# A change to a kernel

A Trainium2 kernel in Tile. Each change is traced through the code before it is run; then its result is given, and at the end why.

## The inputs

From the reference program:

~~~python
D_MODEL = 1024
BATCH = 1
SEQ = 512
DEPTH = 2
GRID_W = 64
CTX_LEN = 256
N_MIXERS = 3
N_POOL_LAYERS = len(range(0, DEPTH, N_MIXERS))
N_DIFF_LAYERS = len(range(1, DEPTH, N_MIXERS))
N_NAT_LAYERS = len(range(2, DEPTH, N_MIXERS))
D_FF = ((8 * D_MODEL // 3 + 255) // 256) * 256
N_MOD = 9
POOL_WINDOWS = (2, 4, 8, 16)
POOL_GROUPS = len(POOL_WINDOWS)
POOL_GW = D_MODEL // POOL_GROUPS
DIFF_HEADS = 8
DIFF_HD = D_MODEL // DIFF_HEADS // 2
NAT_HEADS = 16
NAT_HD = D_MODEL // NAT_HEADS
NAT_WIN_ROWS = 8
NAT_WIN_COLS = 16
ROPE_THETA = 10000.0
Q_BLOCK = 128
NORM_EPS = 1e-6
kernel_name = 'hybrid_pool_diffattn_natten_macaron_dit'
_drawn_inputs = setup_inputs
def setup_inputs(seed: int = 0) -> dict:
    key = jax.random.key(seed)
    ks = jax.random.split(key, 24)
    D = D_MODEL
    def nrm(k, shape, std):
        return jax.random.normal(k, shape, jnp.float32) * std
    return {
        'x': nrm(ks[0], (BATCH, SEQ, D), 1.0),
        'c': nrm(ks[1], (BATCH, D), 1.0),
        'ctx': nrm(ks[2], (BATCH, CTX_LEN, D), 1.0),
        'c_ctx': nrm(ks[3], (D,), 1.0),
        'ada_w': nrm(ks[4], (DEPTH, D, N_MOD * D), 0.5 * D ** -0.5),
        'ada_b': nrm(ks[5], (DEPTH, N_MOD * D), 0.01),
        'norm_g': 1.0 + nrm(ks[6], (DEPTH, 3, D), 0.1),
        'ffn_w_in': nrm(ks[7], (DEPTH, 2, D, 2 * D_FF), D ** -0.5),
        'ffn_w_out': nrm(ks[8], (DEPTH, 2, D_FF, D), D_FF ** -0.5),
        'pool_w': nrm(ks[9], (N_POOL_LAYERS, POOL_GROUPS, POOL_GW, POOL_GW), POOL_GW ** -0.5),
        'pool_scale': 1.0 + nrm(ks[10], (N_POOL_LAYERS, D), 0.1),
        'diff_w_qkv': nrm(ks[11], (N_DIFF_LAYERS, D, 3 * D), D ** -0.5),
        'diff_lam': nrm(ks[12], (N_DIFF_LAYERS, 4, DIFF_HD), 0.1),
        'diff_subln_g': 1.0 + nrm(ks[13], (N_DIFF_LAYERS, 2 * DIFF_HD), 0.1),
        'diff_w_o': nrm(ks[14], (N_DIFF_LAYERS, D, D), D ** -0.5),
        'nat_w_qkv': nrm(ks[15], (N_NAT_LAYERS, D, 3 * D), D ** -0.5),
        'nat_b_qkv': nrm(ks[16], (N_NAT_LAYERS, 3 * D), 0.01),
        'nat_rpb': nrm(ks[17], (N_NAT_LAYERS, NAT_HEADS, 2 * NAT_WIN_ROWS - 1, 2 * NAT_WIN_COLS - 1), 0.1),
        'nat_w_o': nrm(ks[18], (N_NAT_LAYERS, D, D), D ** -0.5),
        'nat_b_o': nrm(ks[19], (N_NAT_LAYERS, D), 0.01),
        'final_g': 1.0 + nrm(ks[20], (D,), 0.1),
    }
def setup_inputs(seed=0):
    import zlib
    import numpy as np
    out = dict(_drawn_inputs(seed))
    spreads = {}
    factors = {'ada_b': 3.593, 'diff_lam': 4.199, 'diff_subln_g': 2.956}
    for name, (base, spread) in spreads.items():
        noise = np.random.default_rng([zlib.crc32(name.encode()), seed]).standard_normal(out[name].shape)
        drawn = base * np.exp(spread * noise) if base else spread * noise
        out[name] = __import__('jax').numpy.asarray(drawn.astype(out[name].dtype))
    for name, factor in factors.items():
        out[name] = (out[name] * factor).astype(out[name].dtype)
    return out
~~~

## The kernel

This version passes the check below. Parts that the changes do not touch are left out, as marked.

~~~python
import math
from collections import deque
from contextlib import ExitStack
import numpy as np
import concourse.bass as bass
import concourse.tile as tile
from concourse import mybir
from concourse.masks import make_identity
from concourse._compat import with_exitstack
F32 = mybir.dt.float32
F32R = mybir.dt.float32r
AF = mybir.ActivationFunctionType
ALU = mybir.AluOpType
AX = mybir.AxisListType
PSUM = bass.MemoryType.PSUM
P = 128
D = 1024
KD = D // P
NL = 512
NC = 256
DFF = 2816
NF = DFF // P
NB = NF // 2
HEADS = 8
EPS = 1e-6
WINDOWS = (2, 4, 8, 16)
LAM_INIT = 0.8 - 0.6 * math.exp(-0.3 * 1)
PAD = 8
AHEAD = 6
RAW_AHEAD = 4
ADA_POOL = 5
WO1 = 6
class Half:
    def __init__(self, name, n, segs):
        self.name, self.n, self.segs = name, n, segs
        self.acc = None
        self.rstd = None
@with_exitstack
def dit_kernel(ctx: ExitStack, tc: tile.TileContext, a: dict, out: bass.AP):
    nc = tc.nc
    base = ctx.enter_context(tc.tile_pool(name="base", bufs=1))
    wp = ctx.enter_context(tc.tile_pool(name="wp", bufs=2))
    ident = base.tile([P, P], F32, name="ident")
    make_identity(nc, ident)
    ones = base.tile([P, P], F32, name="ones")
    nc.gpsimd.memset(ones, 1.0)
    eps_t = base.tile([P, 1], F32, name="eps_t")
    nc.gpsimd.memset(eps_t, EPS)
    xl = base.tile([P, KD, NL], F32, name="xl")
    xc = base.tile([P, KD, NC], F32, name="xc")
    H768 = [Half("a", 384, [(xl, 0, 384, 0, 0)]), Half("b", 384, [(xl, 384, 128, 0, 0), (xc, 0, 256, 1, 128)])]
    H512 = [Half("c", 256, [(xl, 0, 256, 0, 0)]), Half("d", 256, [(xl, 256, 256, 0, 0)])]
    def hn_tile(dt=F32R):
        return base.tile([P, NL + NC], dt, name="hn", tag="hn", bufs=16)
    mT = [base.tile([P, 9, KD, 2], F32, name=f"mT{l}") for l in range(2)]
    gsT = [base.tile([P, 3, KD, 2], F32, name=f"gsT{l}") for l in range(2)]
    vecT = base.tile([P, 81], F32, name="vecT")
    abT = base.tile([P, 2, 72], F32, name="abT")
    sT = base.tile([P, KD, 32], F32, name="sT")
    lam_neg = base.tile([P, 1], F32, name="lam_neg")
    subg = base.tile([P, 1], F32, name="subg")
    V_G, V_FIN, V_PS, V_SUB = 16, 64, 72, 80
    corr_cols = {}
    corr = base.tile([P, 32], F32, name="corr")
    col = 0
    for w in WINDOWS:
        left = [w / (w // 2 + t) for t in range(w // 2)]
        right = [w / (w - 1 - i) for i in range(w // 2 - 1)]
        corr_cols[w] = (col, len(left), col + len(left), len(right))
        for v in left + right:
            nc.gpsimd.memset(corr[:, col:col + 1], float(v))
            col += 1
    raw_jobs, raw_tiles, raw_left = [], {}, {}
    items, item_of, split = [], {}, {}
    state = {"raw": 0, "item": 0}
    scope = {}
    RING, RAWS = 8, {False: 3, True: 3}
    def raw_job(dma, small=False):
        raw_jobs.append((dma, small))
        raw_left[len(raw_jobs) - 1] = 0
        return len(raw_jobs) - 1
    def add_item(key, raws, fn, needs=None):
        for r in raws:
            raw_left[r] += 1
        item_of[key] = len(items)
        items.append((raws, fn, needs))
    def issue_raw(upto, must=False):
        while state["raw"] < min(upto, len(raw_jobs)):
            r = state["raw"]
            dma, small = raw_jobs[r]
            room = sum(1 for q in raw_tiles if raw_jobs[q][1] == small) < RAWS[small]
            if not room or (small and "wrs" not in scope):
                assert not must
                return
            if small:
                t = scope["wrs"].tile([P, 512], F32, name="wrs", tag="wrs", bufs=RAWS[True])
            else:
                t = wp.tile([P, 1024], F32, name="wraw", tag="wraw", bufs=RAWS[False])
# ... lines 99 to 101 left out
    def issue(upto):
        while state["item"] < min(upto, len(items)):
            n = state["item"]
            raws, fn, needs = items[n]
            if len(split) >= RING or (needs and needs not in scope):
                return
            state["item"] += 1
            issue_raw(max(raws) + 1, must=True)
            src = fn([raw_tiles[r] for r in raws])
            hi = wp.tile([P, 512], F32R, name="whi", tag="whi", bufs=RING)
            lo = wp.tile([P, 512], F32R, name="wlo", tag="wlo", bufs=RING)
# ... lines 113 to 115 left out
            for r in raws:
                raw_left[r] -= 1
                if raw_left[r] == 0:
                    del raw_tiles[r]
            for m in range(n + 1, min(n + 1 + RAW_AHEAD, len(items))):
                issue_raw(max(items[m][0]) + 1)
    def weights(key, keep=False, ahead=AHEAD):
        n = item_of[key]
        issue(n + 1 + ahead)
        return split[n] if keep else split.pop(n)
    def half(m):
        return lambda raws: raws[0][:, m * 512:(m + 1) * 512]
    def stemp():
        return scope["ws"].tile([P, 512], F32, name="ws", tag="ws", bufs=3)
    sums = {}
    def pre(c, which):
        def f(raws):
            g, u = raws[0], raws[1]
            g0, g1, u0, u1 = g[:, 0:512], g[:, 512:1024], u[:, 0:512], u[:, 512:1024]
            if which == "S1":
                return sums.pop((c, "S1"))
            t = stemp()
            if which == "S2":
                s1 = stemp()
                nc.gpsimd.tensor_add(s1, u0, u1)
                sums[(c, "S1")] = s1
                nc.gpsimd.tensor_sub(t, s1, g0)
                sums[(c, "S2")] = t
                return t
            if which == "S3":
                nc.gpsimd.tensor_sub(t, g0, u0)
                return t
            nc.gpsimd.tensor_sub(t, g1, sums.pop((c, "S2")))
            return t
# ... lines 150 to 154 left out
        def load(c):
            for s in range(2):
                c0 = s * DFF + c * P
                raws[(c, s)] = raw_job(lambda t, c0=c0: nc.sync.dma_start(
                    t.rearrange("p (k f) -> p k f", k=KD), w[:, :, c0:c0 + P]))
        def product(c, names):
            for n in names:
                key = ("in", l, which, c, n)
                if n[0] == "A":
                    add_item(key, [raws[(c, int(n[1]) - 1)]], half(int(n[2]) - 1))
                else:
                    add_item(key, [raws[(c, 0)], raws[(c, 1)]], pre((l, which, c), n), "ws")
        def outs(b):
            for q in range(4):
                r = raw_job(lambda t, q=q: nc.sync.dma_start(t.rearrange("p (n e) -> p n e", n=2),
                                                             wo_[:, b, :, q * 256:(q + 1) * 256]), True)
                add_item(("out", l, which, b, q), [r], half(0), "wrs")
# ... lines 172 to 189 left out
    def plan_cols(key, w, rows):
        for m in range(0, rows, 4):
            r = raw_job(lambda t, m=m: nc.sync.dma_start(
                t[:, 0:256 * min(4, rows - m)].rearrange("p (k f) -> p k f", f=256), w[:, m:min(m + 4, rows)]))
            for e in range(min(4, rows - m) // 2):
                add_item(key + (m // 2 + e,), [r], half(e))
    def plan_qk(h):
        w = a["diff_w_qkv"][0].rearrange("(k p) f -> p k f", p=P)
        for s in range(2):
            c0 = s * D + h * P
            r = raw_job(lambda t, c0=c0: nc.sync.dma_start(t.rearrange("p (k f) -> p k f", k=KD),
                                                           w[:, :, c0:c0 + P]))
            for e in range(2):
                add_item(("qk", h, s, e), [r], half(e))
    PROD = {"A11": "B11", "A12": "B21", "S2": "T2", "S3": "T3", "S1": "T1", "S4": "B22", "A22": "T4"}
    ORDER = ["A11", "A12", "S2", "S3", "S1", "S4", "A22"]
    LAST = ["A11", "A12", "S2", "S3", "A22", "S1", "S4"]
    PLAIN = ["A11", "A21", "A12", "A22"]
    Y_AT = {2: 6}
# ... lines 209 to 217 left out
        else:
            plan_cols(("v", m), wqkv[:, :, 2 * D + m * 256:2 * D + (m + 1) * 256], KD)
    wo_rows = a["diff_w_o"][0].rearrange("(k p) f -> p k f", p=P)
    for s in range(4):
        plan_cols(("wo1", s), wo_rows[:, 0:WO1, s * 256:(s + 1) * 256], WO1)
    for s in range(4):
        plan_cols(("wo2", s), wo_rows[:, WO1:HEADS, s * 256:(s + 1) * 256], HEADS - WO1)
    plan_ffn(1, 1)
    bg = deque()
    def drain(n):
        for _ in range(n):
            if bg:
                bg.popleft()()
    def drain_all():
        while bg:
            bg.popleft()()
    ada_list = [(0, v) for v in (2, 4, 3, 5, 7, 6, 8)] + [(1, v) for v in (1, 0, 2, 4, 3, 5, 7, 6, 8)]
    ada_state = {"dma": 0, "mm": 0}
    def derive_gs(l, i, ks):
        g0 = V_G + (l * 3 + i) * KD
        for cond in range(2):
            nc.vector.scalar_tensor_tensor(gsT[l][:, i, ks, cond], mT[l][:, 3 * i + 1, ks, cond], 1.0,
                                           vecT[:, g0:g0 + KD][:, ks], op0=ALU.add, op1=ALU.mult)
    def derive(l, v):
        m = mT[l]
        if v in (1, 4, 7):
            derive_gs(l, v // 3, slice(0, KD))
        elif v in (2, 8):
            nc.vector.tensor_scalar_mul(m[:, v], m[:, v], 0.5)
        elif v == 5 and l == 0:
            for cond in range(2):
                nc.vector.tensor_mul(m[:, v, :, cond], m[:, v, :, cond], vecT[:, V_PS:V_PS + KD])
    def ada_finish(l, v, ev, bank):
        tr = bank("ada_tr")
        for t in range(2):
            nc.tensor.transpose(tr[:, t * P:(t + 1) * P], ev[:, t * P:(t + 1) * P], ident)
        for t in range(2):
            src = tr[:, t * P:(t + 1) * P].rearrange("p (j x) -> p j x", x=32)[:, :, 0:2]
            dst = mT[l][:, v].rearrange("p (j t) c -> p t j c", t=2)[:, t]
            b = abT[:, l, v * KD:(v + 1) * KD].rearrange("p (j t) -> p t j", t=2)[:, t]
            nc.vector.tensor_tensor(dst, src, b.unsqueeze(2).to_broadcast([P, 4, 2]), op=ALU.add)
        derive(l, v)
    class Ada:
        def __init__(self, fp, bank):
            self.fp, self.bank = fp, bank
            self.ps = None
            self.raw = {}
            self.pending = None
            self.total = len(ada_list) * KD
        def load(self, upto):
            while ada_state["dma"] < min(upto, self.total):
                n = ada_state["dma"]
                l, v = ada_list[n // KD]
                k = n % KD
                t = self.fp.tile([P, D], F32, name="araw", tag="araw", bufs=2)
                nc.sync.dma_start(t, a["ada_w"][l, k * P:(k + 1) * P, v * D:(v + 1) * D])
                self.raw[n] = t
                ada_state["dma"] += 1
        def tick(self, count):
            for _ in range(count):
                n = ada_state["mm"]
                if n >= self.total:
                    self.flush()
                    break
                self.load(n + 2)
                k = n % KD
                if k == 0:
                    self.ps = self.bank("ada_ps")
                raw = self.raw.pop(n)
                for j in range(4):
                    nc.tensor.matmul(self.ps[32 * j:32 * (j + 1), 0:256], sT[:, k, :], raw[:, j * 256:(j + 1) * 256],
                                     start=(k == 0), stop=(k == KD - 1), tile_position=(0, 32 * j))
                ada_state["mm"] += 1
                self.load(n + 3)
                if k == 1:
                    self.flush()
                if k == KD - 1:
                    ev = tmp(self.fp)
                    nc.vector.tensor_copy(ev[:, 0:256], self.ps[:, 0:256])
                    self.pending = (n // KD, ev)
        def require(self, l, *vs):
            for v in vs:
                n = ada_list.index((l, v))
                while ada_state["mm"] < (n + 1) * KD:
                    self.tick(1)
                if self.pending is not None and self.pending[0] == n:
                    self.flush()
        def align(self):
            while ada_state["mm"] % KD:
                self.tick(1)
            self.flush()
        def flush(self):
            if self.pending is not None:
                m, ev = self.pending
                self.pending = None
                ada_finish(*ada_list[m], ev, self.bank)
    def tmp(pool, dt=F32):
        return pool.tile([P, 384], dt, name="tmp", tag="tmp", bufs=10)
    def squares(h, k, dst):
        for x, c0, n, _, off in h.segs:
            nc.scalar.activation(dst[:, off:off + n], x[:, k, c0:c0 + n], AF.Square)
    def norm_square(pool, h, k, eng):
        if k == 0:
            h.acc = [base.tile([P, 384], F32, name="acc", tag="acc", bufs=2)[:, :h.n]]
            squares(h, k, h.acc[0])
        else:
            dst = tmp(pool)[:, :h.n]
            squares(h, k, dst)
            if k == KD - 1:
                h.acc.append(dst)
            else:
                eng.tensor_add(h.acc[0], h.acc[0], dst)
    def rstd_of(pool, st, nb, count):
        rs = pool.tile([P, 8], F32, name="rs", tag="rs", bufs=2)[:, :nb]
        nc.scalar.activation(rs, st, AF.Sqrt, scale=1.0 / count, bias=eps_t)
        nc.vector.reciprocal(rs, rs)
        return rs
    def token_sums(ps, col, acc):
        for b in range(acc[0].shape[-1] // P):
            for n, t in enumerate(acc):
                nc.tensor.matmul(ps[:, col + b:col + b + 1], t[:, b * P:(b + 1) * P], ones[:, 0:1],
                                 start=(n == 0), stop=(n == len(acc) - 1))
    def diagonal(diag, rs, nb):
        nc.vector.tensor_mul(diag[:, 0:nb * P].rearrange("p (b n) -> p b n", n=P),
                             ident.unsqueeze(1).to_broadcast([P, nb, P]),
                             rs.unsqueeze(2).to_broadcast([P, nb, P]))
    def spread(diag, ps, nb):
        nc.tensor.matmul(ps[:, 0:nb * P], ones, diag[:, 0:nb * P], start=True, stop=True)
    def stat_steps(pool, bank, h, keep=True):
        nb = h.n // P
        st_ = {}
        def sums():
            st_["ps"] = bank("st")
            token_sums(st_["ps"], 400, h.acc)
            rs = rstd_of(pool, st_["ps"][:, 400:400 + nb], nb, D)
            st_["diag"] = tmp(pool)
            diagonal(st_["diag"], rs, nb)
        def out_():
            ps = st_["ps"]
            spread(st_["diag"], ps, nb)
            h.rstd = ps[:, 0:h.n]
            if keep:
                t = tmp(pool)[:, :h.n]
                nc.scalar.copy(t, h.rstd)
                h.rstd = t
        return sums, out_
    def norm_stat(pool, bank, h, keep=True):
        for f in stat_steps(pool, bank, h, keep):
            f()
    def scaled(pool, h, k, l, i, dst):
        for x, c0, n, cond, off in h.segs:
            nc.vector.scalar_tensor_tensor(dst[:, off:off + n], x[:, k, c0:c0 + n], gsT[l][:, i, k, cond:cond + 1],
                                           h.rstd[:, off:off + n], op0=ALU.mult, op1=ALU.mult)
    def modulated(pool, h, k, l, i, t):
        scaled(pool, h, k, l, i, t)
        for _, _, n, cond, off in h.segs:
            nc.scalar.activation(t[:, off:off + n], t[:, off:off + n], AF.Identity,
                                 bias=mT[l][:, 3 * i, k, cond:cond + 1])
    def split_into(dst, src, eng=None):
        nc.scalar.copy(dst[0], src)
        (eng or nc.vector).tensor_sub(dst[1], src, dst[0].bitcast(F32))
    def direct(pool, h, k, l, i, place, t=None):
        t = tmp(pool)[:, :h.n] if t is None else t
        scaled(pool, h, k, l, i, t)
        for seg in h.segs:
            _, _, n, cond, off = seg
            shifted(place(seg), t[:, off:off + n], mT[l][:, 3 * i, k, cond:cond + 1])
    def shifted(dst, t, sh):
        nc.scalar.activation(dst[0], t, AF.Identity, bias=sh)
        nc.vector.scalar_tensor_tensor(dst[1], t, sh, dst[0].bitcast(F32), op0=ALU.add, op1=ALU.subtract)
    def mm3(ps, whi, wlo, hi, lo, start, stop):
        nc.tensor.matmul(ps, whi, hi, start=start, stop=False)
        nc.tensor.matmul(ps, whi, lo, start=False, stop=False)
        nc.tensor.matmul(ps, wlo, hi, start=False, stop=stop)
    class FFN:
        def __init__(self, l, which, halves, fp, bank, ada=None, rate=0, spare=()):
            self.l, self.which, self.halves = l, which, halves
            self.n = halves[0].n
            self.fp, self.bank, self.ada, self.rate = fp, bank, ada, rate
            self.i = 0 if which == 0 else 2
            self.gate_v = 2 if which == 0 else 8
            self.h, self.forms, self.acc = {}, {}, {}
            self.whole, self.pair, self.spare = {}, {}, list(spare)
        def form_tiles(self, j, names):
            for pair, own in ((("B11", "B21"), True), (("B22", "T3"), True), (("T1", "T2"), False)):
                if pair[0] not in names:
                    continue
                for part in range(2):
                    if own:
                        t = hn_tile()
                    else:
                        t = self.fp.tile([P, NL + NC], F32R, name="hn2", tag="hn2", bufs=12)
                    for m, f in enumerate(pair):
                        self.forms.setdefault((f, j), []).append(t[:, m * 384:m * 384 + self.n])
            if "T4" in names:
                if j % 2 == 0:
                    self.t4 = [self.fp.tile([P, NL + NC], F32R, name="hn2", tag="hn2", bufs=12) for _ in range(2)]
                self.forms[("T4", j)] = [t[:, (j % 2) * 384:(j % 2) * 384 + self.n] for t in self.t4]
        def first_half(self, k):
# ... lines 417 to 422 left out
            if j == 3:
                if self.spare:
                    self.whole[k] = self.spare.pop(0)
                elif k < 4:
                    self.whole[k] = base.tile([P, 384], F32, name="acc", tag="acc", bufs=2)[:, :self.n]
# ... lines 428 to 431 left out
        def pair_mod(self, j, pool=None):
            fp, (ha, hb), l, i = self.fp, self.halves, self.l, self.i
            t = (pool or fp).tile([P, 792], F32, name="h_hi", tag="h_hi", bufs=2)
            b12, b22 = t[:, 0:self.n], t[:, 396:396 + self.n]
            modulated(fp, hb, j, l, i, b12)
            modulated(fp, hb, j + 4, l, i, b22)
            if j not in self.whole:
                for k in (j, j + 4):
                    self.whole[k] = tmp(fp)[:, :self.n]
                    modulated(fp, ha, k, l, i, self.whole[k])
            self.pair[j] = (b12, b22)
        def pair_first(self, j, plain=False):
            F = self.forms
# ... lines 445 to 457 left out
        def pair_rest(self, j):
            t2, t21 = self.whole.pop(j), self.whole.pop(j + 4)
            nc.gpsimd.tensor_sub(t21, t2, t21)
            split_into(self.forms[("T2", j)], t2)
            split_into(self.forms[("T4", j)], t21)
        def ps_tile(self):
            return self.bank("prod")[:, :self.n]
        def product(self, c, name, ps=None, ks=range(4)):
            ps = self.ps_tile() if ps is None else ps
            key = ("in", self.l, self.which, c, name)
            hi, lo = [t.rearrange("p (k f) -> p k f", k=4) for t in weights(key, keep=ks[-1] != 3)]
            for j in ks:
                bh, bl = self.forms[(PROD[name], j)]
                mm3(ps, hi[:, j, :], lo[:, j, :], bh, bl, j == 0, j == 3)
            return ps
        def use(self, c, name, ps):
            A = self.acc.setdefault(c, {})
            fp = self.fp
            if name == "A11":
                A["t"] = tmp(fp)[:, :self.n]
                nc.scalar.copy(A["t"], ps)
            elif name == "A12":
                A["s"] = tmp(fp)[:, :self.n]
                nc.vector.tensor_add(A["s"], ps, A["t"])
                nc.scalar.activation(A["s"], A["s"], AF.Silu)
            elif name == "S2":
                nc.vector.tensor_add(A["t"], ps, A["t"])
            elif name == "S3":
                A["U3"] = tmp(fp)[:, :self.n]
                nc.vector.tensor_add(A["U3"], ps, A["t"])
            elif name == "S1":
                A["v"] = tmp(fp)[:, :self.n]
                nc.vector.tensor_add(A["t"], ps, A["t"])
                nc.vector.tensor_add(A["v"], ps, A["U3"])
            elif name == "S4":
                nc.vector.tensor_add(A["t"], ps, A["t"])
                nc.scalar.activation(A["t"], A["t"], AF.Silu)
                if "u" in A:
                    self.hidden(c, 1, A["v"], A["t"])
            else:
                A["u"] = tmp(fp)[:, :self.n] if c == NF - 1 else A["U3"]
                nc.vector.tensor_sub(A["u"], A["U3"], ps)
                self.h[c] = self.hidden_tiles()
                self.hidden(c, 0, A["u"], A["s"])
                if "v" in A:
                    self.hidden(c, 1, A["v"], A["t"])
                    del self.acc[c]
        def hidden_tiles(self):
            return [self.fp.tile([P, 792], F32R, name=nm, tag=nm, bufs=2) for nm in ("h_hi", "h_lo")]
        def hidden(self, c, m, up, gate):
            nc.vector.tensor_mul(up, up, gate)
            split_into([t[:, m * self.n:(m + 1) * self.n] for t in self.h[c]], up)
        def run(self, c, names):
            for n in names:
                self.use(c, n, self.product(c, n))
        def y_k(self, b, k, m):
            h = self.halves[m]
            hi, lo = [t.rearrange("p (n e) -> p n e", n=2)
                      for t in weights(("out", self.l, self.which, b, k // 2), keep=True)]
            ps = self.bank("y")[:, :self.n]
            es = slice((k % 2) * P, (k % 2 + 1) * P)
            cols = slice(m * self.n, (m + 1) * self.n)
            for n in range(2):
                hh, hl = self.h[2 * b + n]
                mm3(ps, hi[:, n, es], lo[:, n, es], hh[:, cols], hl[:, cols], n == 0, n == 1)
            for x, c0, n, cond, off in h.segs:
                nc.vector.scalar_tensor_tensor(x[:, k, c0:c0 + n], ps[:, off:off + n],
                                               mT[self.l][:, self.gate_v, k, cond:cond + 1],
                                               x[:, k, c0:c0 + n], op0=ALU.mult, op1=ALU.add)
        def y(self, b):
            if self.ada is not None:
                self.ada.require(self.l, self.gate_v)
            for k in range(KD):
                for m in range(2):
                    self.y_k(b, k, m)
                if k % 2 == 1:
                    split.pop(item_of[("out", self.l, self.which, b, k // 2)])
                if k % 3 == 2:
                    self.tick()
            for n in range(2):
                del self.h[2 * b + n]
        def tick(self, n=1):
            if self.ada is not None:
                self.ada.tick(n)
        def first(self, lead):
            W = {(c, n): [t.rearrange("p (k f) -> p k f", k=4)
                          for t in weights(("in", self.l, self.which, c, n), keep=True)]
                 for c in range(2) for n in PLAIN}
            part = [(c, s) for c in range(2) for s in ("A1", "A2")]
            def block(pss, n, form, j, start, stop):
                for c, s in part:
                    hi, lo = W[(c, s + n)]
                    mm3(pss[(c, s)], hi[:, j, :], lo[:, j, :], *self.forms[(form, j)], start, stop)
            one = {q: self.ps_tile() for q in part}
            for j in range(4):
                block(one, "1", "B11", j, j == 0, j == 3)
            sums, out_ = lead()
            sums()
            kept = {}
            for q in part:
                kept[q] = tmp(self.fp)[:, :self.n]
                nc.scalar.copy(kept[q], one[q])
            two = {q: self.ps_tile() for q in part}
            for j in range(4):
                block(two, "2", "B21", j, j == 0, j == 3)
                if j == 0:
                    out_()
                    self.pair_mod(0)
                if j == 1:
                    self.pair_mod(1)
            three = {q: self.ps_tile() for q in part}
            for j in range(4):
                self.pair_first(j)
                block(three, "1", "T1", j, j == 0, False)
                block(three, "2", "B22", j, False, j == 3)
                if j < 2:
                    self.pair_mod(j + 2)
                self.pair_rest(j)
            for c in range(2):
                for n in PLAIN:
                    split.pop(item_of[("in", self.l, self.which, c, n)])
            for c in range(2):
                self.h[c] = self.hidden_tiles()
                for m, pss in ((0, two), (1, three)):
                    g, u = [tmp(self.fp)[:, :self.n] for _ in range(2)]
                    nc.vector.tensor_add(g, pss[(c, "A1")], kept[(c, "A1")])
                    nc.scalar.activation(g, g, AF.Silu)
                    nc.vector.tensor_add(u, pss[(c, "A2")], kept[(c, "A2")])
                    self.hidden(c, m, u, g)
        def middle(self):
            for c in range(2, NF):
                order = ORDER if c < NF - 1 else LAST
                at_ = Y_AT.get(c, 4)
                self.run(c, order[:at_])
                self.tick()
                if c % 2 == 0:
                    self.y(c // 2 - 1)
                self.run(c, order[at_:])
                self.tick(self.rate)
            if self.ada is not None:
                self.ada.align()
        def finish(self, each, steps):
            for m, h in enumerate(self.halves):
                for k in range(KD):
                    self.y_k(NB - 1, k, m)
                    each(h, k, m)
                    if m == 1 and k % 2 == 1:
                        split.pop(item_of[("out", self.l, self.which, NB - 1, k // 2)])
                    if m == 1 and k == 2:
                        sums, out_ = steps()
                        sums()
                    if m == 1 and k == 4:
                        out_()
                    if m == 1 and k > 4:
                        drain(2)
    def make_bank(pool, bufs=8):
        def bank(name):
            return pool.tile([P, 512], F32, name=name, tag="b", bufs=bufs)
        return bank
    stage_ps = ctx.enter_context(ExitStack())
    bank = make_bank(stage_ps.enter_context(tc.tile_pool(name="psA", bufs=1, space=PSUM)))
    stage = ctx.enter_context(ExitStack())
    fp1 = stage.enter_context(tc.tile_pool(name="fp1", bufs=1))
    class Both:
        second = None
        LATE = ("h_hi", "h_lo", "wrs", "araw")
        def tile(self, shape, dt, name, tag, bufs):
            return (self.second if tag in self.LATE else fp1).tile(shape, dt, name=name, tag=tag, bufs=bufs)
    fp = Both()
    f0 = FFN(0, 0, H768, fp, bank)
    scope["ws"] = fp
    with tc.tile_pool(name="st", bufs=1) as st:
        vec = st.tile([P, P], F32, name="vec")
        ab = st.tile([72, 2, P], F32, name="ab")
        nc.scalar.dma_start(vec[0:8], a["c"].rearrange("o (k p) -> (o k) p", p=P))
        nc.scalar.dma_start(vec[8:16], a["c_ctx"].rearrange("(k p) -> k p", p=P))
        nc.scalar.dma_start(vec[16:64], a["norm_g"].rearrange("l i (k p) -> (l i k) p", p=P))
        nc.scalar.dma_start(vec[64:72], a["final_g"].rearrange("(k p) -> k p", p=P))
        nc.scalar.dma_start(vec[72:80], a["pool_scale"].rearrange("o (k p) -> (o k) p", p=P))
        nc.scalar.dma_start(vec[80:81], a["diff_subln_g"])
        lamt = st.tile([P, 4, 64], F32, name="lamt")
        def st_tile():
            return st.tile([P, D], F32, name="str", tag="str", bufs=4)
        def x_load(t):
            src = a["ctx"][0, (t - 4) * P:(t - 3) * P] if t >= 4 else a["x"][0, t * P:(t + 1) * P]
            r = [fp.tile([P, NL + NC], F32, name="hn2", tag="hn2", bufs=12)[:, 0:512] for _ in range(2)]
            for hf in range(2):
                nc.sync.dma_start(r[hf], src[:, hf * 512:(hf + 1) * 512])
            return r
        def x_turn(t, r):
            dst = xc if t >= 4 else xl
            c0 = (t - 4 if t >= 4 else t) * P
            for hf in range(2):
                tp = bank("tp").rearrange("p (k n) -> p k n", k=4)
                for kk in range(4):
                    nc.tensor.transpose(tp[:, kk, :], r[hf][:, kk * P:(kk + 1) * P], ident)
                nc.vector.tensor_copy(dst[:, hf * 4:hf * 4 + 4, c0:c0 + P], tp)
        ada_src = a["ada_w"][0].rearrange("(k p) (c j e) -> p k c j e", p=P, j=4, e=P)
        def ada_load(j, r):
            t = st_tile()
            for kk in range(2):
                nc.sync.dma_start(t.rearrange("p (k c e) -> p k c e", k=2, c=4)[:, kk], ada_src[:, 2 * r + kk, 0:4, j, :])
            return t
# ... lines 661 to 671 left out
        def more():
            if coming:
                pend.append(ada_load(*coming.pop(0)))
# ... lines 675 to 683 left out
        def ada_sum(j):
            ps = bank("ada_ps")
            for r in range(4):
                t = pend.pop(0).rearrange("p (k c e) -> p k c e", k=2, c=4)
                for kk in range(2):
                    k = 2 * r + kk
                    for m in range(4):
                        nc.tensor.matmul(ps[32 * m:32 * (m + 1), 0:P], sT[:, k, :], t[:, kk, m, :],
                                         start=(k == 0), stop=(k == KD - 1), tile_position=(0, 32 * m))
                more()
            return ps
        def ada_use(j, ps):
            ev = tmp(fp)
            nc.vector.tensor_copy(ev[:, 0:P], ps[:, 0:P])
            tr = bank("ada_tr")
            nc.tensor.transpose(tr[:, 0:P], ev[:, 0:P], ident)
            trv = tr[:, 0:P].rearrange("p (m x) -> p m x", x=32)
            ks = slice(j, j + 5, 4)
            for n, v in enumerate((0, 1)):
                b = abT[:, 0, v * KD:(v + 1) * KD][:, ks]
                nc.vector.tensor_tensor(mT[0][:, v, ks, :], trv[:, 2 * n:2 * n + 2, 0:2],
                                        b.unsqueeze(2).to_broadcast([P, 2, 2]), op=ALU.add)
            derive_gs(0, 0, ks)
            f0.pair_mod(j, st)
        for h in H768:
            norm_stat(fp, bank, h)
        ada_use(0, ada_sum(0))
        issue(7)
        for j in range(4):
            f0.pair_first(j, plain=True)
            f0.pair_rest(j)
            ps = ada_sum(j + 1) if j < 3 else None
            if j == 0:
                pss = {n: f0.ps_tile() for n in ORDER}
            for n in ORDER:
                f0.product(0, n, pss[n], [j])
            if j < 3:
                ada_use(j + 1, ps)
        nc.sync.dma_start(lamt.rearrange("p r e -> p (r e)"),
                          a["diff_lam"].rearrange("o r e -> o (r e)").to_broadcast([P, 256]))
        lt = st.tile([P, 2, 64], F32, name="lt")
        ls = st.tile([P, 2], F32, name="ls")
        for j in range(2):
            nc.vector.tensor_mul(lt[:, j, :], lamt[:, 2 * j, :], lamt[:, 2 * j + 1, :])
        nc.vector.reduce_sum(ls, lt, axis=AX.X)
        le = st.tile([P, 2], F32, name="le")
        nc.scalar.activation(le, ls, AF.Exp)
        nc.vector.tensor_sub(lam_neg, le[:, 1:2], le[:, 0:1])
        nc.vector.tensor_scalar_add(lam_neg, lam_neg, -LAM_INIT)
    fp2 = stage.enter_context(tc.tile_pool(name="fp2", bufs=1))
    fp.second = fp2
    scope["wrs"] = fp
    ada = Ada(fp, bank)
    f0.ada, f0.rate = ada, 1
    for n in ORDER:
        f0.use(0, n, pss[n])
    for n in ORDER:
        f0.run(1, [n])
        ada.tick(1)
    f0.middle()
    ada.require(0, 4, 3, 5)
    def each_square(h, k, m):
        norm_square(fp, h, k, nc.gpsimd if k < 6 else nc.vector)
    f0.finish(each_square, lambda: stat_steps(fp, bank, H768[0]))
    last = stat_steps(fp, bank, H768[1])
    last[0]()
    ada.tick(4)
    last[1]()
    L0, C0, WID = PAD, PAD + NL + PAD, PAD + NL + PAD + NC + PAD
    sets = [(0, L0, NL, 0), (1, C0, NC, NL)]
    adds = [0]
    dT = {}
    def pool_diff(k):
        w = WINDOWS[k // 2]
        hp = fp.tile([P, 792], F32, name="hp", tag="h_hi", bufs=2)
        for z in (0, PAD + NL, C0 + NC):
            nc.gpsimd.memset(hp[:, z:z + PAD], 0.0)
        for h in H768:
            t = tmp(fp)
            scaled(fp, h, k, 0, 1, t)
            for x, c0, n, cond, off in h.segs:
                o = (C0 if cond else L0) + c0
                nc.scalar.activation(hp[:, o:o + n], t[:, off:off + n], AF.Identity,
                                     bias=mT[0][:, 3, k, cond:cond + 1])
        cur, width, step = hp, WID, 1
        while step < w:
            nxt_ = fp.tile([P, 792], F32, name="pa", tag="h_lo", bufs=2)
            width -= step
            eng = nc.gpsimd if adds[0] % 3 != 2 else nc.vector
            adds[0] += 1
            eng.tensor_add(nxt_[:, :width], cur[:, 0:width], cur[:, step:step + width])
            cur, step = nxt_, step * 2
        c0, nl, c1, nr = corr_cols[w]
        dT[k] = [hn_tile(), hn_tile()]
        for _, o, n, d0 in sets:
            s = cur[:, o - w // 2:o - w // 2 + n]
            nc.vector.tensor_mul(s[:, 0:nl], s[:, 0:nl], corr[:, c0:c0 + nl])
            if nr:
                nc.vector.tensor_mul(s[:, n - nr:n], s[:, n - nr:n], corr[:, c1:c1 + nr])
            h = hp[:, o:o + n]
            nc.vector.scalar_tensor_tensor(h, s, 1.0 / w, h, op0=ALU.mult, op1=ALU.subtract)
            split_into([t[:, d0:d0 + n] for t in dT[k]], h)
    def pool_mm(gi):
        ws = [[t.rearrange("p (m e) -> p m e", m=2) for t in weights(("pool", gi))]]
        hi, lo = ws[0]
        for eh in range(2):
            k = 2 * gi + eh
            es = slice(eh * P, (eh + 1) * P)
            for cond, o, n, d0 in sets:
                x = xc if cond else xl
                ps = bank("yp")[:, :n]
                for cc in range(2):
                    dh, dl = [t[:, d0:d0 + n] for t in dT[2 * gi + cc]]
                    mm3(ps, hi[:, cc, es], lo[:, cc, es], dh, dl, cc == 0, cc == 1)
                nc.vector.scalar_tensor_tensor(x[:, k, :], ps, mT[0][:, 5, k, cond:cond + 1], x[:, k, :],
                                               op0=ALU.mult, op1=ALU.add)
            for h in H768:
                norm_square(fp, h, k, nc.vector)
        for k in (2 * gi, 2 * gi + 1):
            del dT[k]
    for k in range(2):
        pool_diff(k)
    for gi in range(4):
        if gi < 3:
            pool_diff(2 * gi + 2)
            pool_diff(2 * gi + 3)
        ada.tick(ADA_POOL)
        pool_mm(gi)
    ada.require(0, 7, 6)
    def lead(f, m, keep=True, queue=True):
        sums, out_ = stat_steps(f.fp, f.bank, f.halves[m], keep)
        def out_queue():
            out_()
            if m == 0 and queue:
                for k in range(KD):
                    bg.append(lambda k=k: f.first_half(k))
        return sums, out_queue
    f1 = FFN(0, 1, H768, fp, bank, ada, 1)
    for f in lead(f1, 0):
        f()
    drain_all()
    f1.first(lambda: lead(f1, 1))
    f1.middle()
    ada.require(1, 1, 0)
    f2 = FFN(1, 0, H768, fp, bank, ada, 1)
    f1.finish(each_square, lambda: lead(f2, 0))
    drain_all()
    f2.first(lambda: lead(f2, 1))
    f2.middle()
    ada.require(1, 4, 3, 5, 7, 6, 8)
    ada.flush()
    hn = {}
    def att_half(pool, h, k):
        if k not in hn:
            hn[k] = (hn_tile(), hn_tile())
        def place(seg):
            _, c0, n, cond, _ = seg
            o = c0 + (NL if cond else 0)
            return [t[:, o:o + n] for t in hn[k]]
        direct(pool, h, k, 1, 1, place)
    def lead_att():
        sums, out_ = stat_steps(fp, bank, H768[0])
        def out_queue():
            out_()
            for k in range(KD):
                bg.append(lambda k=k: att_half(fp, H768[0], k))
        return sums, out_queue
    f2.finish(each_square, lead_att)
    drain_all()
    scope.clear()
    stage.close()
    stage = ctx.enter_context(ExitStack())
    apool = stage.enter_context(tc.tile_pool(name="ap", bufs=1))
    class Alias:
        def tile(self, shape, dt, name, tag, bufs):
            if tag == "tmp":
                return apool.tile([P, NL], dt, name=name, tag="rot", bufs=3)[:, 0:384]
            return apool.tile(shape, dt, name=name, tag=tag, bufs=bufs)
    ap = Alias()
    cos_t = apool.tile([P, NL], F32, name="cos_t")
    sin_t = apool.tile([P, NL], F32, name="sin_t")
    nc.sync.dma_start(cos_t, a["rope_cos"])
    nc.sync.dma_start(sin_t, a["rope_sin"])
    on2 = apool.tile([P, 4, NL], F32, name="on2")
    on1 = xc.rearrange("p k n -> p (k n)").rearrange("p (h n) -> p h n", n=NL)
    z0 = apool.tile([P, 4 * HEADS], F32, name="z0")
    osum = apool.tile([P, 4 * HEADS], F32, name="osum")
    def on(h):
        return on1[:, h, :] if h < 4 else on2[:, h - 4, :]
    swap = [i ^ 16 for i in range(32)]
    NK = NL + NC
    NKT = NK // P
    LO_, HI_ = slice(0, 64), slice(64, 128)
    def rope(ps):
        qs = ap.tile([P, NL], F32, name="qs", tag="rot", bufs=3)
        t2 = ap.tile([P, NL], F32, name="t2", tag="rot", bufs=3)
        t1 = ap.tile([P, NL], F32, name="t1", tag="rot", bufs=3)
        nc.scalar.copy(qs, ps)
        nc.vector.tensor_mul(t1, ps, cos_t)
        nc.vector.stream_shuffle(t2, qs, swap)
        nc.gpsimd.tensor_mul(t2, t2, sin_t)
        nc.gpsimd.tensor_add(t1, t1, t2)
        return t1
    def proj(ps, h, s, cols, keep=False):
        for e in range(2):
            hi, lo = [t.rearrange("p (k f) -> p k f", k=4) for t in weights(("qk", h, s, e), keep)]
            for kk in range(4):
                k = 4 * e + kk
                mm3(ps, hi[:, kk, :], lo[:, kk, :], hn[k][0][:, cols], hn[k][1][:, cols], k == 0, k == KD - 1)
    def k_split(kt, src, cols):
        k0, k1 = kt
        nc.scalar.copy(k0[LO_, cols], src[LO_])
        nc.scalar.copy(k1[HI_, cols], src[HI_])
        nc.vector.tensor_sub(k0[HI_, cols], src[LO_], k0[LO_, cols].bitcast(F32))
        nc.vector.tensor_sub(k1[LO_, cols], src[HI_], k1[HI_, cols].bitcast(F32))
    qkt = {}
    def piece_q(h):
        qt = [ap.tile([P, NL], F32R, name=f"q{n}", tag=f"q{n}", bufs=2) for n in range(3)]
        kt = [ap.tile([P, NK], F32R, name=f"k{n}", tag=f"k{n}", bufs=2) for n in range(2)]
# ... lines 903 to 913 left out
    def piece_k(h):
        ps = bank("pj")
        proj(ps, h, 1, slice(0, NL), keep=True)
        k_split(qkt[h][1], rope(ps), slice(0, NL))
    def piece_kc(h):
        ps = bank("pj")[:, :NC]
        proj(ps, h, 1, slice(NL, NK))
        k_split(qkt[h][1], ps, slice(NL, NK))
    vt = {}
    def piece_v(p, t):
        if p not in vt:
            vt[p] = (ap.tile([P, NKT, 256], F32R, name="v_hi", tag="v_hi", bufs=1),
                     ap.tile([P, NKT, 256], F32R, name="v_lo", tag="v_lo", bufs=1))
# ... lines 927 to 937 left out
    def score(s, j):
# ... lines 939 to 943 left out
        sc = pp.tile([P, 2, 512], F32, name="sc", tag="sc", bufs=2)
# ... lines 945 to 949 left out
        mx = ap.tile([P, 1], F32, name="mx", tag="mx", bufs=4)
        nc.vector.reduce_max(mx, sc[:, :, 0:384], axis=AX.XY)
        nc.vector.tensor_scalar_mul(mx, mx, -0.125)
        p = ap.tile([P, NK], F32, name="p", tag=f"p{j}", bufs=3 - 2 * j)
        z = z0[:, s:s + 1] if j == 0 else ap.tile([P, 1], F32, name="z1", tag="z1", bufs=2)
# ... lines 955 to 957 left out
    def combine(s):
        p0, z0_ = soft.pop((s, 0))
        p1, z1_ = soft.pop((s, 1))
        r = ap.tile([P, 1], F32, name="r", tag="r", bufs=2)
        nc.vector.reciprocal(r, z1_)
        nc.vector.scalar_tensor_tensor(r, r, lam_neg, z0_, op0=ALU.mult, op1=ALU.mult)
        nc.vector.scalar_tensor_tensor(p0, p1, r, p0, op0=ALU.mult, op1=ALU.add)
        soft[s] = p0
    aT = {}
    def transpose(s, half):
        qt = s % 4
        if qt % 2 == 0 and half == 0:
            aT["hi"] = ap.tile([P, NKT, 256], F32R, name="aT_hi", tag="aT_hi", bufs=1)
            aT["lo"] = ap.tile([P, NKT, 256], F32R, name="aT_lo", tag="aT_lo", bufs=1)
# ... lines 972 to 980 left out
    def pv(h, qh):
        vh, vl = vt[h // 2]
        es = slice((h % 2) * P, (h % 2 + 1) * P)
        ps = bank("pv")[:, :256]
        for kt in range(NKT):
            mm3(ps, vh[:, kt, es], vl[:, kt, es], aT["hi"][:, kt, :], aT["lo"][:, kt, :], kt == 0, kt == NKT - 1)
        nc.scalar.copy(on(h)[:, qh * 256:(qh + 1) * 256], ps)
    def sub_sum(h):
        sq = ap.tile([P, NL], F32, name="osq", tag="rot", bufs=3)
        nc.scalar.activation(sq, on(h), AF.Square)
        ps = bank("osum")
        for b in range(4):
            nc.tensor.matmul(ps[:, b:b + 1], sq[:, b * P:(b + 1) * P], ones[:, 0:1], start=True, stop=True)
        nc.vector.tensor_copy(osum[:, 4 * h:4 * h + 4], ps[:, 0:4])
    def sub_rstd(ha, hb):
        s = slice(4 * ha, 4 * hb)
        nc.vector.tensor_mul(z0[:, s], z0[:, s], z0[:, s])
        nc.vector.tensor_scalar_mul(z0[:, s], z0[:, s], EPS * P)
        nc.vector.tensor_add(osum[:, s], osum[:, s], z0[:, s])
        nc.scalar.activation(osum[:, s], osum[:, s], AF.Sqrt, scale=1.0 / P)
        nc.vector.reciprocal(osum[:, s], osum[:, s])
    def sub_norm(h):
        ps = bank("orstd")
        dg = ap.tile([P, NL], F32, name="diag", tag="rot", bufs=3)
        diagonal(dg, osum[:, 4 * h:4 * h + 4], 4)
        spread(dg, ps, 4)
        nc.vector.scalar_tensor_tensor(on(h), on(h), subg, ps, op0=ALU.mult, op1=ALU.mult)
    ot = {}
    def sub_split(h):
        ot[h] = [hn_tile()[:, :NL], hn_tile()[:, :NL]]
        split_into(ot[h], on(h))
    def add_o(ps, k, c0, n):
        nc.vector.scalar_tensor_tensor(xl[:, k, c0:c0 + n], ps, mT[1][:, 5, k, 0:1], xl[:, k, c0:c0 + n],
                                       op0=ALU.mult, op1=ALU.add)
    def o_block(ps, key, heads, k, cols, keep):
        es = slice((k % 2) * P, (k % 2 + 1) * P)
        for n, h in enumerate(heads):
            hi, lo = [t[:, (n % 2) * 256:(n % 2 + 1) * 256][:, es]
                      for t in weights((key, k // 2, n // 2), keep=keep or n % 2 == 0)]
            mm3(ps, hi, lo, ot[h][0][:, cols], ot[h][1][:, cols], n == 0, n == len(heads) - 1)
    def piece_wo1(k):
        ps = bank("yo")
        o_block(ps, "wo1", range(WO1), k, slice(0, NL), k % 2 == 0)
        add_o(ps, k, 0, NL)
    before, after = {}, {}
    def at(d, s, f, *args):
        d.setdefault(s, []).append(lambda: f(*args))
# ... lines 1028 to 1060 left out
    pp = stage_ps.enter_context(tc.tile_pool(name="psB", bufs=1, space=PSUM))
# ... lines 1062 to 1067 left out
    for s in range(4 * HEADS + 3):
# ... lines 1069 to 1080 left out
        for f in before.get(s, []):
            f()
        if 0 <= u < 4 * HEADS and u % 2 == 1:
            pv(u // 4, (u % 4) // 2)
        for f in after.get(s, []):
# ... lines 1086 to 1093 left out
    for m, h in enumerate(H512):
        c0 = h.segs[0][1]
        for k in range(KD):
# ... lines 1097 to 1099 left out
            norm_square(ap, h, k, nc.vector)
            if m == 1 and k == 3:
                steps = lead(f3, 0, keep=False)
                steps[0]()
            if m == 1 and k == 6:
                steps[1]()
            if m == 1 and k > 6:
                drain(2)
    for s in range(4):
# ... lines 1109 to 1113 left out
    fp = stage.enter_context(tc.tile_pool(name="fpC", bufs=1))
    bank = make_bank(stage.enter_context(tc.tile_pool(name="psC", bufs=1, space=PSUM)))
    scope["ws"] = scope["wrs"] = fp
    f3.fp, f3.bank = fp, bank
    def lead_c():
        norm_stat(fp, bank, H512[0])
        return lead(f3, 1)
# ... lines 1121 to 1124 left out
    def final_k(g, k):
# ... lines 1126 to 1130 left out
        for b in range(2):
# ... lines 1132 to 1134 left out
            nc.tensor.transpose(dst[:, (k % 4) * P:(k % 4 + 1) * P], t[:, b * P:(b + 1) * P], ident)
            if k % 4 == 3 and g is H512[0]:
                o = hn_tile(F32)[:, 0:512]
                nc.scalar.copy(o, dst)
                fin[g.name][(b, k // 4)] = o
    def final_out(g):
# ... lines 1141 to 1143 left out
        for half in range(2):
            for b in range(2):
                o = hn_tile(F32)[:, 0:512]
                src = fin[g.name][(b, half)]
                if g is H512[0]:
                    nc.gpsimd.tensor_mul(o, src, rs[:, b:b + 1].to_broadcast([P, 512]))
                elif b == 0:
# ... lines 1151 to 1154 left out
    def each(h, k, m):
        norm_square(fp, h, k, nc.gpsimd if k < 6 else nc.vector)
        if k >= 2:
            final_k(h, k - 2)
        if k == KD - 1:
            final_k(h, k - 1)
            final_k(h, k)
    f3.finish(each, lambda: (lambda: final_out(H512[0]), lambda: None))
    final_out(H512[1])
_INS = ['x', 'c', 'ctx', 'c_ctx', 'ada_w', 'ada_b', 'norm_g', 'ffn_w_in', 'ffn_w_out', 'pool_w', 'pool_scale',
        'diff_w_qkv', 'diff_lam', 'diff_subln_g', 'diff_w_o', 'final_g']
def _rope_tables():
    t = np.arange(NL)
    inv = (np.float32(10000.0) ** (-np.arange(0, 32, 2, dtype=np.float32) / np.float32(32))).astype(np.float32)
    row = (t // 64).astype(np.float32)[:, None] * inv
    colm = (t % 64).astype(np.float32)[:, None] * inv
    cos = np.empty((P, NL), np.float32)
    sin = np.empty((P, NL), np.float32)
# ... lines 1173 to 1178 left out
def _arrays(inputs):
    arrays = {n: np.ascontiguousarray(inputs[n]) for n in _INS}
    arrays["rope_cos"], arrays["rope_sin"] = _rope_tables()
    return arrays
def kernel(**inputs):
# ... lines 1184 to 1187 left out
    for name, arr in _arrays(inputs).items():
        arrays[f"in_{name}"] = arr
        aps[name] = nc.dram_tensor(f"in_{name}", arr.shape, mybir.dt.from_np(arr.dtype), kind="ExternalInput").ap()
    out = nc.dram_tensor("out_0", (1, NL, D), F32, kind="ExternalOutput").ap()
# ... lines 1192 to 1196 left out
~~~

## The check

Each version is built for the chip and then run in the instruction-level simulator with its race detector on. The run must end, and the outputs must be finite and agree with the reference within bounds. A version can fail by a data race, a semaphore race, a deadlock, NaN or inf, wrong values, a read of memory that it has not written, or a refusal by the build. The simulator fills memory that was never written with NaN and refuses most reads of bytes that still belong to an earlier tile. Tile gives a tile its slot at its first write; tiles of one tag take their slots in the order in which the code first writes them, while other ready work may be reordered; a deadlock over slots is found when the kernel is built.

## Change 1, to the kernel above

~~~diff
--- before.py
+++ after.py
@@ -29,6 +29,7 @@
 AHEAD = 6
 RAW_AHEAD = 4
 ADA_POOL = 5
+UNTIL = (5, 8, 11, 16)
 WO1 = 6
 class Half:
     def __init__(self, name, n, segs):
@@ -263,7 +264,7 @@
             self.ps = None
             self.raw = {}
             self.pending = None
-            self.total = len(ada_list) * KD
+            self.total = self.limit = len(ada_list) * KD
         def load(self, upto):
             while ada_state["dma"] < min(upto, self.total):
                 n = ada_state["dma"]
@@ -276,7 +277,7 @@
         def tick(self, count):
             for _ in range(count):
                 n = ada_state["mm"]
-                if n >= self.total:
+                if n >= self.limit:
                     self.flush()
                     break
                 self.load(n + 2)
@@ -295,17 +296,14 @@
                     ev = tmp(self.fp)
                     nc.vector.tensor_copy(ev[:, 0:256], self.ps[:, 0:256])
                     self.pending = (n // KD, ev)
-        def require(self, l, *vs):
-            for v in vs:
-                n = ada_list.index((l, v))
-                while ada_state["mm"] < (n + 1) * KD:
-                    self.tick(1)
-                if self.pending is not None and self.pending[0] == n:
-                    self.flush()
-        def align(self):
-            while ada_state["mm"] % KD:
+        def require(self, l, v):
+            n = ada_list.index((l, v))
+            while ada_state["mm"] < (n + 1) * KD:
                 self.tick(1)
-            self.flush()
+            if self.pending is not None and self.pending[0] == n:
+                self.flush()
+        def until(self, n):
+            self.limit = n * KD
         def flush(self):
             if self.pending is not None:
                 m, ev = self.pending
@@ -595,7 +593,9 @@
                 self.run(c, order[at_:])
                 self.tick(self.rate)
             if self.ada is not None:
-                self.ada.align()
+                while ada_state["mm"] < self.ada.limit:
+                    self.tick()
+                self.ada.flush()
         def finish(self, each, steps):
             for m, h in enumerate(self.halves):
                 for k in range(KD):
@@ -735,18 +735,19 @@
     scope["wrs"] = fp
     ada = Ada(fp, bank)
     f0.ada, f0.rate = ada, 1
+    ada.until(UNTIL[0])
     for n in ORDER:
         f0.use(0, n, pss[n])
     for n in ORDER:
         f0.run(1, [n])
         ada.tick(1)
     f0.middle()
-    ada.require(0, 4, 3, 5)
     def each_square(h, k, m):
         norm_square(fp, h, k, nc.gpsimd if k < 6 else nc.vector)
     f0.finish(each_square, lambda: stat_steps(fp, bank, H768[0]))
     last = stat_steps(fp, bank, H768[1])
     last[0]()
+    ada.until(UNTIL[1])
     ada.tick(4)
     last[1]()
     L0, C0, WID = PAD, PAD + NL + PAD, PAD + NL + PAD + NC + PAD
@@ -809,7 +810,7 @@
             pool_diff(2 * gi + 3)
         ada.tick(ADA_POOL)
         pool_mm(gi)
-    ada.require(0, 7, 6)
+    ada.tick(UNTIL[1] * KD)
     def lead(f, m, keep=True, queue=True):
         sums, out_ = stat_steps(f.fp, f.bank, f.halves[m], keep)
         def out_queue():
@@ -823,15 +824,14 @@
         f()
     drain_all()
     f1.first(lambda: lead(f1, 1))
+    ada.until(UNTIL[2])
     f1.middle()
-    ada.require(1, 1, 0)
     f2 = FFN(1, 0, H768, fp, bank, ada, 1)
     f1.finish(each_square, lambda: lead(f2, 0))
     drain_all()
     f2.first(lambda: lead(f2, 1))
+    ada.until(UNTIL[3])
     f2.middle()
-    ada.require(1, 4, 3, 5, 7, 6, 8)
-    ada.flush()
     hn = {}
     def att_half(pool, h, k):
         if k not in hn:
~~~

### Trace

1. The diff, hunk by hunk.
- `UNTIL = (5, 8, 11, 16)`: a module constant counting entries of `ada_list`.
- `Ada.__init__`: a new attribute `limit`, equal at first to `total`.
- `tick`: the stop test moves from `total` to `limit`; `load` keeps `total`.
- `require` takes a single `v`; `align` is gone; `until(n)` sets `limit = n * KD`.
- End of `middle`: `align()` becomes ticks up to `limit`, then `flush`.
- Main code: `until(5)` before f0 and `until(8)` before `ada.tick(4)`; `require(0, 4, 3, 5)` goes; `require(0, 7, 6)` becomes `ada.tick(64)`; `until(11)` before `f1.middle`; `require(1, 1, 0)` goes; `until(16)` before `f2.middle`; the last require and flush go. Touched indirectly: tag `araw` (2 slots), `tmp` (10), bank tag `b` (8), `mT`, `gsT`. No tile, tag or shape is added.

2. Number the work. `ada_list` is 0:(0,2), 1:(0,4), 2:(0,3), 3:(0,5), 4:(0,7), 5:(0,6), 6:(0,8), 7:(1,1), 8:(1,0), 9:(1,2), 10:(1,4), 11:(1,3), 12:(1,5), 13:(1,7), 14:(1,6), 15:(1,8). That is 16 entries, total = 128. The limits are 40, 64, 88 and 128, all multiples of 8, so no entry is stopped midway by a limit.

3. f0, limit 40. The loop over ORDER with `ada.tick(1)` gives mm = 7. At c = 2, `self.tick()` runs n = 7 (k = 7), copies the bank into `ev` and sets pending to entry 0. `self.y(0)` calls `require(0, 2)`: n = 0, mm = 8, so its while is skipped and `self.pending[0] == n` flushes. mT[0][:,2] is written and halved before the first `y_k` reads it.

4. Does `middle` reach 40? An even c ticks 1 + 2 (k = 2 and 5 in `y`) + 1, an odd c ticks 2; ten pairs offer 60, and 7 + 60 = 67. mm stops at 40 and later ticks only flush. n = 39 sets pending to entry 4, which the next tick flushes through `n >= self.limit`. The tail while is not entered. Entries 0 to 4 are finished.

5. Could a wait loop in Python spin now that `tick` may refuse? `require` loops while mm < (n+1)*8. Its one remaining printed caller is `y`, with gates (0,2), (0,8), (1,2), needing 8, 56 and 72. Their phases begin at mm 0, 64 and 64 under limits 40, 88 and 88 for the first two; (1,2) is called in f2 under limit 128 with mm already 88. Each target lies under the active limit. The tail loop in `middle` compares with `limit` itself, and tick advances while n < limit, so it terminates. The call in `y` passes one v, matching the new signature. No call to `align` or to a many-argument `require` survives in the printed code.

6. Pool stage. `until(8)` precedes `ada.tick(4)`, so mm goes 40 to 44. `pool_diff` reads gsT[0][:,1] (entry 1) and mT[0][:,3] (entry 2); `pool_mm` reads mT[0][:,5] (entry 3). All were flushed in f0, with `derive` folding pool_scale into v = 5. Then four times ADA_POOL = 5: 49, 54, 59, 64. After n = 63 pending is entry 7, and `ada.tick(UNTIL[1] * KD)` finds 64 >= 64, flushes and breaks on its first trip.

7. f1 reads gsT[0][:,2] (entry 4), mT[0][:,6] (entry 5) and gate 8 (entry 6). Entry 6 ends at n = 55 and is flushed at n = 57 (k = 1). So all of them precede `lead(f1, 0)`. `first` contains no tick, so setting `until(11)` after it loses nothing.

8. f1.middle: 64 to 88 needs 24 of 60 offered ticks. Entries 8, 9, 10 are done. f2 reads gsT[1][:,0] (entry 7), mT[1][:,0] (entry 8) and gate 2 (entry 9). Those are ready before `f1.finish` runs `lead(f2, 0)` and queues `first_half`. The printed limits cover the removed `require(1, 1, 0)`.

9. f2.middle: 88 to 128 needs 40 of 60. The last n = 127 sets pending to entry 15, flushed by a later tick or the final `flush`. Attention uses entries 10, 11 and 12, f3 uses 13, 14, 15; all are written before `stage.close()`. f3's constructor is not printed; its need is covered whether or not it has an ada object.

10. `araw` has two slots. Does halting at a limit leave loads that block? At n = 39 `load(42)` issues 40 and 41, which sit in both slots. n = 40 first calls `load(42)`, a no-op, pops raw 40, multiplies, then `load(43)` takes the slot that raw 40 frees. The consumer of the slot to be reused is written before the next first write, so no slot cycle forms. The dictionary `self.raw` persists in the same object, hence no KeyError. At n = 127 `min(upto, self.total)` caps the loads, so none reads past the weights.

11. PSUM banks. Is an open `ada_ps` now held across more bank users? Formerly f0 ended at 67, aligned to 72, then 76 after the four ticks; now 44. Both are 4 mod 8, so the pool stage opens and closes accumulation at identical places. The tile opened at n = 48 (gi = 0) lives until n = 55 (gi = 2), across eight `yp` tiles and one `ada_tr`, but these release promptly into the other seven slots. In the middles the tile simply stops being opened after the limit. Since each limit is a multiple of 8, no `ada_ps` is open during `first`, where three groups of four banks are requested.

12. `tmp`, ten slots: how long does `ev` live? Normally until k = 1 of the next entry; at a limit until the next tick, which is sooner. The longest hold is from n = 63 across `pool_mm(3)` with its four square tiles (the first square of a chain is in `acc`). It ends at the added tick, before f1 allocates hidden-unit temporaries. `use` residents in a middle trip are t, s, U3, v plus `ev`: five of ten.

13. Accumulation bits. `ada_ps` starts each column tile with `start=(k == 0)` on disjoint quadrants 32j; in the Trainium skill's PSUM page the clear covers the bank by the quadrants written, so the four chains do not disturb one another. Entries remain whole, eight matmuls to each chain, in the same order, so values are unchanged.

14. Hazards from moved work. `ada_finish` writes mT and gsT slices; flushes are in program order ahead of every reader, and Tile places the waits. No manual semaphore or dependency was removed with `align` or `require`.

15. Weighing. No step found a missing entry, an endless loop or a slot cycle. The riskiest access is f1's norm and gate after the pool stage, where the count must be exactly 64: 44 + 4*5 meets it, and `ada.tick(UNTIL[1] * KD)` would fill any shortfall and flushes the pending entry. For f2, `while ada_state["mm"] < self.ada.limit` closes it. The forecast is a pass.

Verdict before the run: it passes the check (chance of passing: 95 in 100).

### Result

The version passed the check.

## Why change 1 passed

A near version read memory that it had not written, or went out of bounds:

~~~text
RuntimeError: Attempt to read data for sbuf tensor mT0_72 (id: 11) accessed memory that's uninitialized
~~~

From that version to this one:

~~~diff
--- before.py
+++ after.py
@@ -297,4 +297,10 @@
                     nc.vector.tensor_copy(ev[:, 0:256], self.ps[:, 0:256])
                     self.pending = (n // KD, ev)
+        def require(self, l, v):
+            n = ada_list.index((l, v))
+            while ada_state["mm"] < (n + 1) * KD:
+                self.tick(1)
+            if self.pending is not None and self.pending[0] == n:
+                self.flush()
         def until(self, n):
             self.limit = n * KD
@@ -518,4 +524,6 @@
                                                x[:, k, c0:c0 + n], op0=ALU.mult, op1=ALU.add)
         def y(self, b):
+            if self.ada is not None:
+                self.ada.require(self.l, self.gate_v)
             for k in range(KD):
                 for m in range(2):
~~~

The easiest place to break is the first `self.y(0)` of `f0`. Seven ticks follow the `f0.run(1, [n])` calls, and the tick before `y` at c = 2 runs n = 7. That tick only copies the bank into `ev` and sets `self.pending` to entry 0, (0, 2). `mT[0][:, 2]` is not written until `flush` calls `ada_finish`. `y_k` reads it at once as `mT[self.l][:, self.gate_v, k, cond:cond + 1]`.

The next ordinary flush would come at n = 9 (`if k == 1`), inside `y` after its k = 5. `self.ada.require(self.l, self.gate_v)` closes the gap: `ada_state["mm"]` is already 8, so it adds no tick, but `self.pending[0] == n` holds and it flushes.

The near version lacks `require` and its call, and the simulator reports uninitialized data in `mT0_72`, a tile of layer 0. The column is not printed, so the gate column is inferred from the code. The rule is the check's: a version can fail by a read of memory that it has not written, and here the read of never-written bytes in `y_k` is refused.

The other gates do not need the call. (0, 8) is flushed at n = 57, before `f1`, and (1, 2) is finished under the limit 88, before `f2`. The removed calls are covered by the limits 40, 64, 88 and 128, which the ordinary ticks already reach; the tail loop of `middle` is never entered, and `ada.tick(UNTIL[1] * KD)` only flushes the pending entry.

On a chip. No chip run of this version is shown, and a pass in the simulator leaves that open.

The trace in hindsight. The forecast was right. Step 3 decided it: pending entry 0, flushed by `require` before the first gate read. Step 5 is false in "needing 8, 56 and 72": (1,2) is entry 9 and needs 80. Its "begin at mm 0, 64 and 64" is false too: `f2` begins at 88. Step 10's "issues 40 and 41" is false: `load(41)` at n = 38 issued 40, so only 41 is new. Step 12's "The longest hold is from n = 63" is false: `ev` of n = 47 is held to n = 49, across `pool_mm(0)` and two `pool_diff` calls. Step 15's "the count must be exactly 64" is false: `f1`'s last entry is flushed at n = 57. The pass settles the slot and bank doubts in the build and simulator only; f3's constructor was left out.

To carry over. When explicit requests for deferred work are replaced by limits, find for each consumer the step that publishes the result, not the one that computes it. An entry whose matmuls are complete may still be pending at its first read.
